# First unit of each later normalised phase computed as a plain fp32 matmul from the raw weights, with the next unit's low split moved into the post-norm

A Trainium2 kernel in raw Bass, reviewed for correctness before it was run.

## The reference

~~~python
import jax
import jax.numpy as jnp
from jax import lax
import numpy as np
D_MODEL = 2048
BATCH = 1
SEQ = 256
DEPTH = 2
CHUNK = 64
Q_BLOCK = 128
EPS = 1e-6
M_HEADS = 4
M_DQK = 128
M_DV = 256
F_HEADS = 8
F_DH = 128
G_HEADS = 4
G_DK = 256
G_DV = 512
G_RANK = 16
G_TAU = 16.0
D_FF = 5632
CONV_W = 3
N_EVEN = (DEPTH + 1) // 2
N_ODD = DEPTH // 2
EVEN_SIZES = (M_HEADS * M_DQK, M_HEADS * M_DQK, M_HEADS * M_DV, M_HEADS * M_DV, 2 * M_HEADS,
              F_HEADS * F_DH, F_HEADS * F_DH, F_HEADS * F_DH, F_HEADS)
EVEN_IN = sum(EVEN_SIZES)
EVEN_OUT = M_HEADS * M_DV + F_HEADS * F_DH
ODD_SIZES = (G_HEADS * G_DK, G_HEADS * G_DK, G_HEADS * G_DV, G_HEADS * G_DV, G_RANK)
ODD_IN = sum(ODD_SIZES)
ODD_OUT = G_HEADS * G_DV
kernel_name = "hybrid_mlstm_fox_gla_convffn_block"
def _split(u, sizes):
    return jnp.split(u, np.cumsum(sizes)[:-1].tolist(), axis=-1)
def rms_norm(x, w):
    xf = x.astype(jnp.float32)
    y = xf * lax.rsqrt(jnp.mean(xf * xf, axis=-1, keepdims=True) + EPS)
    return (y * w.astype(jnp.float32)).astype(x.dtype)
def _to_chunks(a):
    b, t, h = a.shape[:3]
    a = a.reshape((b, t // CHUNK, CHUNK, h) + a.shape[3:])
    return jnp.moveaxis(a, (1, 3), (0, 2))
def _from_chunks(a):
    a = jnp.moveaxis(a, (0, 2), (1, 3))
    b, nc, l, h = a.shape[:4]
    return a.reshape((b, nc * l, h) + a.shape[4:])
def mlstm(q, k, v, i_pre, f_pre):
    b, t, h, dk = q.shape
    dv = v.shape[-1]
    f32 = jnp.float32
    qc = _to_chunks(q.astype(f32) * dk ** -0.5)
    kc = _to_chunks(k.astype(f32))
    vc = _to_chunks(v.astype(f32))
    lfc = _to_chunks(jax.nn.log_sigmoid(f_pre.astype(f32)))
    igc = _to_chunks(i_pre.astype(f32))
    causal = jnp.tril(jnp.ones((CHUNK, CHUNK), dtype=bool))
    def step(carry, inp):
        c_st, n_st, m_st = carry
        qb, kb, vb, lf, ig = inp
        cum = jnp.cumsum(lf, axis=-1)
        dmat = cum[..., :, None] - cum[..., None, :] + ig[..., None, :]
        dmat = jnp.where(causal, dmat, -jnp.inf)
        inter = cum + m_st[..., None]
        m_t = jnp.maximum(inter, jnp.max(dmat, axis=-1))
        s = jnp.einsum("bhtd,bhsd->bhts", qb, kb) * jnp.exp(dmat - m_t[..., None])
        g = jnp.exp(inter - m_t)
        num = (jnp.einsum("bhts,bhsv->bhtv", s, vb)
               + g[..., None] * jnp.einsum("bhtd,bhdv->bhtv", qb, c_st))
        den = jnp.sum(s, axis=-1) + g * jnp.einsum("bhtd,bhd->bht", qb, n_st)
        h_out = num / jnp.maximum(jnp.abs(den), jnp.exp(-m_t))[..., None]
        last = cum[..., -1]
        dec = last[..., None] - cum + ig
        m_new = jnp.maximum(last + m_st, jnp.max(dec, axis=-1))
        ws = jnp.exp(dec - m_new[..., None])
        gs = jnp.exp(last + m_st - m_new)
        c_new = gs[..., None, None] * c_st + jnp.einsum("bhs,bhsd,bhsv->bhdv", ws, kb, vb)
        n_new = gs[..., None] * n_st + jnp.einsum("bhs,bhsd->bhd", ws, kb)
        return (c_new, n_new, m_new), h_out
    init = (jnp.zeros((b, h, dk, dv), f32), jnp.zeros((b, h, dk), f32), jnp.zeros((b, h), f32))
    _, hs = lax.scan(step, init, (qc, kc, vc, lfc, igc))
    return _from_chunks(hs)
def forgetting_attention(q, k, v, f_pre):
    b, t, h, d = q.shape
    cum = jnp.cumsum(jax.nn.log_sigmoid(f_pre.astype(jnp.float32)), axis=1).transpose(0, 2, 1)
    nb = t // Q_BLOCK
    q_blocks = q.reshape(b, nb, Q_BLOCK, h, d).transpose(1, 0, 2, 3, 4)
    cum_blocks = cum.reshape(b, h, nb, Q_BLOCK).transpose(2, 0, 1, 3)
    starts = jnp.arange(nb, dtype=jnp.int32) * Q_BLOCK
    key_pos = jnp.arange(t, dtype=jnp.int32)
    scale = d ** -0.5
    def one_block(args):
        qi, cum_i, start = args
        logits = jnp.einsum("bqhd,bkhd->bhqk", qi, k, preferred_element_type=jnp.float32) * scale
        logits = logits + (cum_i[..., :, None] - cum[..., None, :])
        q_pos = start + jnp.arange(Q_BLOCK, dtype=jnp.int32)
        logits = jnp.where(q_pos[:, None] >= key_pos[None, :], logits, -jnp.inf)
        p = jax.nn.softmax(logits, axis=-1)
        return jnp.einsum("bhqk,bkhd->bqhd", p.astype(v.dtype), v)
    out = lax.map(one_block, (q_blocks, cum_blocks, starts))
    return out.transpose(1, 0, 2, 3, 4).reshape(b, t, h, d)
def gla(q, k, v, log_a):
    b, t, h, dk = q.shape
    dv = v.shape[-1]
    f32 = jnp.float32
    qc = _to_chunks(q.astype(f32) * dk ** -0.5)
    kc = _to_chunks(k.astype(f32))
    vc = _to_chunks(v.astype(f32))
    lac = _to_chunks(log_a.astype(f32))
    causal = jnp.tril(jnp.ones((CHUNK, CHUNK), dtype=bool))[:, :, None]
    def step(s_st, inp):
        qb, kb, vb, la = inp
        cum = jnp.cumsum(la, axis=2)
        diff = cum[:, :, :, None, :] - cum[:, :, None, :, :]
        decay = jnp.exp(jnp.where(causal, diff, -jnp.inf))
        attn = jnp.einsum("bhtd,bhsd,bhtsd->bhts", qb, kb, decay)
        o = (jnp.einsum("bhts,bhsv->bhtv", attn, vb)
             + jnp.einsum("bhtd,bhdv->bhtv", qb * jnp.exp(cum), s_st))
        last = cum[:, :, -1:, :]
        s_new = (jnp.exp(last[:, :, 0, :])[..., None] * s_st
                 + jnp.einsum("bhsd,bhsv->bhdv", kb * jnp.exp(last - cum), vb))
        return s_new, o
    _, os_ = lax.scan(step, jnp.zeros((b, h, dk, dv), f32), (qc, kc, vc, lac))
    return _from_chunks(os_)
def even_mixer(h, w_in, m_gate_b, m_norm_w, fox_f_b, w_out):
    b, t, _ = h.shape
    u = h @ w_in
    mq, mk, mv, mo, mg, fq, fk, fv, ff = _split(u, EVEN_SIZES)
    mg = mg + m_gate_b
    hm = mlstm(mq.reshape(b, t, M_HEADS, M_DQK), mk.reshape(b, t, M_HEADS, M_DQK),
               mv.reshape(b, t, M_HEADS, M_DV), mg[..., :M_HEADS], mg[..., M_HEADS:])
    hm = rms_norm(hm.astype(h.dtype), m_norm_w.reshape(M_HEADS, M_DV))
    hm = hm * jax.nn.sigmoid(mo).reshape(b, t, M_HEADS, M_DV)
    hf = forgetting_attention(fq.reshape(b, t, F_HEADS, F_DH), fk.reshape(b, t, F_HEADS, F_DH),
                              fv.reshape(b, t, F_HEADS, F_DH), ff + fox_f_b)
    y = jnp.concatenate([hm.reshape(b, t, -1), hf.reshape(b, t, -1)], axis=-1)
    return y @ w_out
def odd_mixer(h, w_in, a_w2, a_b, g_norm_w, w_out):
    b, t, _ = h.shape
    u = h @ w_in
    gq, gk, gv, gr, ga = _split(u, ODD_SIZES)
    log_a = jax.nn.log_sigmoid((ga @ a_w2 + a_b).astype(jnp.float32)) / G_TAU
    o = gla(gq.reshape(b, t, G_HEADS, G_DK), gk.reshape(b, t, G_HEADS, G_DK),
            gv.reshape(b, t, G_HEADS, G_DV), log_a.reshape(b, t, G_HEADS, G_DK))
    o = rms_norm(o.astype(h.dtype), g_norm_w.reshape(G_HEADS, G_DV))
    o = o * jax.nn.silu(gr).reshape(b, t, G_HEADS, G_DV)
    return o.reshape(b, t, -1) @ w_out
def conv_ffn(h, w_in, conv_w, conv_b, w_out):
    u = h @ w_in
    u = lax.conv_general_dilated(u, conv_w, window_strides=(1,), padding=((CONV_W - 1, 0),),
                                 dimension_numbers=("NWC", "WIO", "NWC"),
                                 feature_group_count=2 * D_FF) + conv_b
    a, g = jnp.split(u, 2, axis=-1)
    return (a * jax.nn.gelu(g, approximate=True)) @ w_out
def setup_inputs(seed: int = 0) -> dict:
    key = jax.random.key(seed)
    ks = jax.random.split(key, 24)
    nrm = jax.random.normal
    d = D_MODEL
    x = nrm(ks[0], (BATCH, SEQ, d), jnp.float32)
    c = nrm(ks[1], (BATCH, d), jnp.float32)
    ada_w = nrm(ks[2], (DEPTH, d, 6 * d), jnp.float32) * (0.5 * d ** -0.5)
    ada_b = 0.02 * nrm(ks[3], (DEPTH, 6 * d), jnp.float32)
    norm_w = 1.0 + 0.05 * nrm(ks[4], (DEPTH, 4, d), jnp.float32)
    even_in_w = nrm(ks[5], (N_EVEN, d, EVEN_IN), jnp.float32) * d ** -0.5
    i_b = 0.1 * nrm(ks[6], (N_EVEN, M_HEADS), jnp.float32)
    f_b = jnp.linspace(3.0, 6.0, M_HEADS)[None, :] + 0.1 * nrm(ks[7], (N_EVEN, M_HEADS), jnp.float32)
    m_gate_b = jnp.concatenate([i_b, f_b], axis=-1)
    m_norm_w = 1.0 + 0.05 * nrm(ks[8], (N_EVEN, M_HEADS * M_DV), jnp.float32)
    fox_f_b = jnp.linspace(1.0, 4.0, F_HEADS)[None, :] + 0.1 * nrm(ks[9], (N_EVEN, F_HEADS), jnp.float32)
    even_out_w = nrm(ks[10], (N_EVEN, EVEN_OUT, d), jnp.float32) * EVEN_OUT ** -0.5
    odd_in_w = nrm(ks[11], (N_ODD, d, ODD_IN), jnp.float32) * d ** -0.5
    gla_a_w2 = nrm(ks[12], (N_ODD, G_RANK, G_HEADS * G_DK), jnp.float32) * G_RANK ** -0.5
    gla_a_b = 0.1 * nrm(ks[13], (N_ODD, G_HEADS * G_DK), jnp.float32)
    gla_norm_w = 1.0 + 0.05 * nrm(ks[14], (N_ODD, G_HEADS * G_DV), jnp.float32)
    odd_out_w = nrm(ks[15], (N_ODD, ODD_OUT, d), jnp.float32) * ODD_OUT ** -0.5
    ffn_in_w = nrm(ks[16], (DEPTH, d, 2 * D_FF), jnp.float32) * d ** -0.5
    ffn_conv_w = nrm(ks[17], (DEPTH, CONV_W, 1, 2 * D_FF), jnp.float32) * CONV_W ** -0.5
    ffn_conv_b = 0.02 * nrm(ks[18], (DEPTH, 2 * D_FF), jnp.float32)
    ffn_out_w = nrm(ks[19], (DEPTH, D_FF, d), jnp.float32) * D_FF ** -0.5
    return {"x": x, "c": c, "ada_w": ada_w, "ada_b": ada_b, "norm_w": norm_w,
            "even_in_w": even_in_w, "m_gate_b": m_gate_b, "m_norm_w": m_norm_w,
            "fox_f_b": fox_f_b, "even_out_w": even_out_w, "odd_in_w": odd_in_w,
            "gla_a_w2": gla_a_w2, "gla_a_b": gla_a_b, "gla_norm_w": gla_norm_w,
            "odd_out_w": odd_out_w, "ffn_in_w": ffn_in_w, "ffn_conv_w": ffn_conv_w,
            "ffn_conv_b": ffn_conv_b, "ffn_out_w": ffn_out_w}
def reference(x, c, ada_w, ada_b, norm_w, even_in_w, m_gate_b, m_norm_w, fox_f_b, even_out_w,
              odd_in_w, gla_a_w2, gla_a_b, gla_norm_w, odd_out_w, ffn_in_w, ffn_conv_w,
              ffn_conv_b, ffn_out_w):
    cond = jax.nn.silu(c)
    for layer in range(DEPTH):
        mod = (cond @ ada_w[layer] + ada_b[layer])[:, None, :]
        sh_m, sc_m, g_m, sh_f, sc_f, g_f = jnp.split(mod, 6, axis=-1)
        h = rms_norm(x, norm_w[layer, 0]) * (1.0 + sc_m) + sh_m
        j = layer // 2
        if layer % 2 == 0:
            y = even_mixer(h, even_in_w[j], m_gate_b[j], m_norm_w[j], fox_f_b[j], even_out_w[j])
        else:
            y = odd_mixer(h, odd_in_w[j], gla_a_w2[j], gla_a_b[j], gla_norm_w[j], odd_out_w[j])
        x = x + g_m * rms_norm(y, norm_w[layer, 1])
        h = rms_norm(x, norm_w[layer, 2]) * (1.0 + sc_f) + sh_f
        y = conv_ffn(h, ffn_in_w[layer], ffn_conv_w[layer], ffn_conv_b[layer], ffn_out_w[layer])
        x = x + g_f * rms_norm(y, norm_w[layer, 3])
    return x
_drawn_inputs = setup_inputs
def setup_inputs(seed=0):
    import zlib
    import numpy as np
    out = dict(_drawn_inputs(seed))
    spreads = {}
    factors = {'m_norm_w': 4.709, 'gla_a_b': 3.974, 'gla_norm_w': 3.87, 'ffn_conv_b': 3.638}
    for name, (base, spread) in spreads.items():
        noise = np.random.default_rng([zlib.crc32(name.encode()), seed]).standard_normal(out[name].shape)
        drawn = base * np.exp(spread * noise) if base else spread * noise
        out[name] = jnp.asarray(drawn.astype(out[name].dtype))
    for name, factor in factors.items():
        out[name] = (out[name] * factor).astype(out[name].dtype)
    return out
~~~

## The kernel before

This version passed the check below.

Parts that the change does not touch are left out, as marked.

~~~python
from contextlib import ExitStack
import numpy as np
import concourse.bass as bass
from concourse import mybir
F32 = mybir.dt.float32
F32R = mybir.dt.float32r
U8 = mybir.dt.uint8
ALU = mybir.AluOpType
ACT = mybir.ActivationFunctionType
AX_X = mybir.AxisListType.X
P = 128
T = 256
TB = T // P
D = 2048
DK = D // P
EPS = 1e-6
LAYERS = 2
M_HEADS, M_DQK, M_DV = 4, 128, 256
F_HEADS, F_DH = 8, 128
G_HEADS, G_DK, G_DV, G_RANK, G_TAU = 4, 256, 512, 16, 16.0
D_FF = 5632
CONV_W = 3
GATES = 16
UNIT = DK * P
RAW_SLOTS, SPLIT_SLOTS = 4, 2
PIECE = 1024
PIECES = D // P * (D // PIECE)
SECTIONS = 6 * LAYERS
ADA_SLOTS = 2
HEAD_SLOTS = 8
FF_GROUPS = (16, 16, 12)
LEVELS = 8
NEG = -1e30
# ... lines 34 to 60 left out
MQ, MK, MO, FQ, FK = 0, 4, 8, 16, 24
GQ, GK, GR = 0, 8, 16
def plan():
    no, down = (0,) * 4, (1, 2, 2, 1) * 4
    phases = [Phase("gates", 0, 1, 1, (0,)),
# ... lines 66 to 70 left out
              Phase("mixed", 0, 1, 16, (0, 0, 0, 0, 1, 1, 1, 1, 1, 2, 2, 1, 1, 1, 0, 0)),
              Phase("ff_up", 0, 8, 4, (1,) * 4, 0), Phase("ff_down", 0, 1, 16, down, 0),
              Phase("ff_up", 0, 8, 4, (1,) * 4, 1), Phase("ff_down", 0, 1, 16, down, 1),
              Phase("ff_up", 0, 6, 4, (1,) * 4, 2),
              Phase("ff_down", 0, 1, 12, (1, 2, 2, 1, 2, 2, 1, 2, 2, 1, 0, 0), 2),
              Phase("gates", 1, 1, 1, (0,)),
              Phase("columns", 1, 4, 4, (2,) * 4, dest=GQ, side="decay"),
              Phase("values", 1, 2, 8, (0,) * 8, side="gla"),
              Phase("columns", 1, 2, 8, (0,) * 8, dest=GR, side="gla", side0=2),
              Phase("mixed", 1, 1, 16, (0, 0, 0, 0, 0, 1, 1, 1, 1, 1, 1, 1, 1, 0, 0, 0)),
              Phase("ff_up", 1, 8, 4, (1,) * 4, 0), Phase("ff_down", 1, 1, 16, no * 4, 0),
              Phase("ff_up", 1, 8, 4, no, 1), Phase("ff_down", 1, 1, 16, no * 4, 1),
              Phase("ff_up", 1, 6, 4, no, 2), Phase("ff_down", 1, 1, 12, no * 3, 2)]
    state = (0, 0, 2 * PIECES, 0)
    for ph in phases:
        state = ph.place(*state)
        starts_gla = ph.side == "gla" and ph.side0 == 0
        ph.head = int(starts_gla or ph.sums or ph.norms or ph.kind in ("ff_up", "ff_down"))
        if ph.side == "mlstm" or (ph.side == "gla" and ph.kind == "columns"):
            ph.peel = 1
    assert state[2] == SECTIONS * PIECES
    return phases, state[0]
def tail(ph):
    return ((2, 3, 0, 1), (0, 1), MO, ACT.Sigmoid) if ph.layer == 0 else \
        ((0, 1, 2, 3), (0, 1, 2, 3), GR, ACT.Silu)
PHASES, UNITS = plan()
X_PIECES = ((0, 0, 1024), (0, 1024, 1024), (1, 0, 1024), (1, 1024, 512), (1, 1536, 512))
S_Y, S_X = 16, 24
S_R, S_RHO, S_EPS, S_WARM = 64, 66, 68, 69
CHUNKS = D // 512
PAUSE = next(ph for ph in PHASES if ph.side == "gla").a0
V_ADAB = 0
V_NORM = V_ADAB + SECTIONS * DK
V_MNORM = V_NORM + LAYERS * 4 * DK
V_GNORM = V_MNORM + M_HEADS * M_DV // P
V_AB = V_GNORM + G_HEADS * G_DV // P
V_GATEB = V_AB + G_HEADS * G_DK // P
V_COEF = V_GATEB + 1
V_CONV = V_COEF + M_HEADS + F_HEADS
FF_TILES = 2 * D_FF // P
V_END = V_CONV + LAYERS * FF_TILES * (CONV_W + 1)
V_AT = 32 * T
REGION = V_AT + TB * D
OWN = {("ff_up", None): 8, ("columns", "fox"): 6, ("values", "fox"): 12, ("columns", "mlstm"): 14,
       ("values", "gla"): 8, ("columns", "gla"): 8}
# ... lines 116 to 131 left out
def repeat(eng, ph, body):
    at = 0
    while at < ph.bodies:
# ... lines 135 to 142 left out
        else:
            body(at)
            at += 1
def first_body(i):
    return isinstance(i, int) and i == 0
def program(nc, w_dram, ada_dram, c_dram, vec_dram, x_dram, ident_dram, causal_dram, blocks_dram, w2_dram, row_dram,
            out_dram):
    with ExitStack() as ctx:
        def sb(name, shape, dt=F32):
            return ctx.enter_context(nc.sbuf_tensor(name, shape, dt))
        def sem(name):
            return ctx.enter_context(nc.semaphore(name))
# ... lines 155 to 224 left out
        bank = [ctx.enter_context(nc.psum_tensor(f"bank{k}", [P, 512], F32)) for k in range(8)]
# ... lines 226 to 277 left out
        block = ctx.enter_context(nc.Block())
        def unit(ph, i, j):
            return ph.n0 + i * ph.units + j
        def fox_pair(ph, i, j):
            return ph.side0 + (i if ph.units == 4 else j // 4), j % 4
        @block.sync
        def _(sp):
            sp.dma_start(cond[:, :], c_dram.broadcast_to([P, D])).then_inc(s_in["c"], 16)
            def head_load(i, j):
                src = ada_dram[bass.ds(i * HEAD_SLOTS + j, 1)].rearrange("a p n -> p (a n)")
                sp.dma_start(region[:, j * PIECE:(j + 1) * PIECE], src).then_inc(s_head[j], 16)
            for j in range(HEAD_SLOTS):
                head_load(0, j)
            sp.dma_start(vec[:, :], vec_dram).then_inc(s_in["vec"], 16)
            sp.dma_start(x[:, :, :], x_dram).then_inc(s_in["x"], 16)
            sp.dma_start(ident[:, :], ident_dram).then_inc(s_in["ident"], 16)
            with sp.Fori(1, 2 * PIECES // HEAD_SLOTS) as i:
                for j in range(HEAD_SLOTS):
                    sp.wait_ge(s_mac, (i - 1) * HEAD_SLOTS + j + 1)
                    head_load(i, j)
            def load_unit(n, slot):
                src = w_dram[bass.ds(n, 1)].rearrange("a p n -> p (a n)")
                sp.dma_start(raw[:, slot, :], src).then_inc(s_raw[slot], 16)
            def load_piece(a, slot):
                src = ada_dram[bass.ds(a, 1)].rearrange("a p n -> p (a n)")
                sp.dma_start(piece[:, slot, :], src).then_inc(s_piece[slot], 16)
            for n in range(RAW_SLOTS):
                load_unit(n, n)
            for a in range(ADA_SLOTS):
                load_piece(2 * PIECES + a, a)
            sp.dma_start(causal[:, :, :], causal_dram).then_inc(s_in["causal"], 16)
            sp.dma_start(extra[:, :], blocks_dram).then_inc(s_in["blocks"], 16)
            sp.wait_ge(s_lo, RAW_SLOTS + 1)
            load_unit(RAW_SLOTS, 0)
            for ph in PHASES:
                def body(i, ph=ph):
                    k = 0
                    for j in range(ph.units):
                        n = unit(ph, i, j)
                        if not isinstance(n, int) or n + RAW_SLOTS + 1 < UNITS:
                            sp.wait_ge(s_lo, RAW_SLOTS + n + 2)
                            load_unit(n + RAW_SLOTS + 1, (ph.n0 + j + 1) % RAW_SLOTS)
                        if ph.a0 == PAUSE and ph.kind == "mixed" and j == 3:
                            sp.wait_ge(s["gla_stored"], G_HEADS)
                            for more in range(ADA_SLOTS):
                                load_piece(PAUSE + more, more)
                        for _ in range(ph.ada[j]):
                            a = ph.a0 + i * ph.per_body + k
                            if not isinstance(a, int) or not (a + ADA_SLOTS >= SECTIONS * PIECES
                                                              or PAUSE <= a + ADA_SLOTS < PAUSE + ADA_SLOTS):
                                sp.wait_ge(s_mac, a + 1)
                                load_piece(a + ADA_SLOTS, k % ADA_SLOTS)
                            k += 1
                if ph.kind == "gates" and ph.layer == 1:
                    sp.wait_ge(s["mlstm_stored"], 2 + M_HEADS)
                    sp.dma_start(g_w2, w2_dram).then_inc(s["loaded_a_w2"], 16)
                straight = ph.per_body > 0 and ph.a_end in (PAUSE, SECTIONS * PIECES)
                kept, ph.peel = ph.peel, max(ph.peel, int(straight))
                repeat(sp, ph, body)
                ph.peel = kept
            for k, (tb, at, size) in enumerate(X_PIECES):
                sp.wait_ge(s_x, len(X_PIECES) * (2 * LAYERS - 1) + k + 1)
                sp.dma_start(out_dram[:, tb, at:at + size], x[:, tb, at:at + size]).then_inc(s_store, 16)
            sp.wait_ge(s_store, 16 * len(X_PIECES))
        @block.scalar
        def _(sc):
            def split(n, slot, raw_slot, uses):
                sc.wait_ge(s_raw[raw_slot], 16 * uses)
                sc.wait_ge(s_unit, n + 1)
                sc.activation(hi[:, slot, :], raw[:, raw_slot, :], ACT.Copy).then_inc(s_hi, 1)
            def split_next(ph, i, j):
                m = ph.n0 + j + 1
                if isinstance(i, int) and unit(ph, i, j) + 1 >= UNITS:
                    return
                split(unit(ph, i, j) + 1, m % SPLIT_SLOTS, m % RAW_SLOTS,
                      m // RAW_SLOTS + i * (ph.units // RAW_SLOTS) + 1)
            means = Tally(s_mean)
            def root(at_, scale=1.0, bias=0.0):
                sc.wait_ge(s_mean, means.step())
                sc.activation(at_, at_, ACT.Sqrt, bias=bias, scale=scale).then_inc(s_root, 1)
            def token_root(at, size):
                root(stat[:, at:at + size], 1.0 / D, stat[:, S_EPS:S_EPS + 1])
            def square_x(q):
                for k, (tb, at, size) in enumerate(X_PIECES):
                    if q == 0:
                        sc.wait_ge(s_in["x"], 16)
                    else:
                        sc.wait_ge(s_x, len(X_PIECES) * (q - 1) + k + 1)
                    col = S_X + 3 * tb + k - 2 * tb
                    sc.activation(yt[:, tb, at:at + size], x[:, tb, at:at + size], ACT.Square,
                                  accum_out=stat[:, col:col + 1]).then_inc(s_xsq, 1)
                    if k == 1:
                        token_root(S_RHO, 1)
                token_root(S_RHO + 1, 1)
            def pre_norm(ph):
                q = 2 * ph.layer + int(ph.kind == "ff_up")
                sh = 6 * ph.layer + 3 * int(ph.kind == "ff_up")
                def scaled(p):
                    sc.wait_ge(s_tp, 8 * q + p + 1)
                    for kt in (2 * p, 2 * p + 1):
                        i_ = sc.activation(y[:, kt, :], bank[4 + p % 4][:, (kt % 2) * T:(kt % 2 + 1) * T], ACT.Identity,
                                           bias=mod[:, sh, kt:kt + 1], scale=alpha[:, kt:kt + 1])
                    i_.then_inc(s_na, 1)
                def high(p):
                    if p % 2 == 0:
                        sc.wait_ge(s_na, 4 * q + p // 2 + 1)
                    else:
                        sc.wait_ge(s_nv, 4 * q + p // 2 + 1)
                    sc.activation(act[:, 2 * p:2 * p + 2, 0:T], y[:, 2 * p:2 * p + 2, :], ACT.Copy).then_inc(s_hh, 1)
                sc.wait_ge(s_alpha, q + 1)
# ... lines 388 to 397 left out
            def square_y(ph, chunk):
                m = 2 * ph.layer + int(ph.kind == "ff_down")
                for tb in range(TB):
                    if tb == 0:
                        sc.wait_ge(s_yt, CHUNKS * m + chunk + 1)
                    else:
                        sc.wait_ge(s_evac, 2 + ph.t0 + chunk + 1)
                    col = S_Y + CHUNKS * tb + chunk
                    done = TB * (CHUNKS * m + chunk) + tb
# ... lines 407 to 420 left out
            def gate_ln():
                sc.wait_ge(s_evac, 2 + 1)
                sc.activation(gate_t1, gates[:, :], ACT.Abs).then_inc(s["gate_abs_exp"], 1)
                sc.wait_ge(s["gate_abs_exp"], 1)
# ... lines 425 to 546 left out
            def gate_function(ph, c):
                _, gated, gate0, func = tail(ph)
                sc.wait_ge(s_evac, 2 + ph.t0 - (0 if c == gated[-1] else 4))
                at_ = region[:, (gate0 + 4 * c) * T:(gate0 + 4 * c + 4) * T]
                sc.activation(at_, at_, func).then_inc(s["output_gate_ready"], 1)
# ... lines 552 to 554 left out
            def gate_tail(ph):
                if ph.layer == 0:
                    gate_function(ph, 0)
                    sc.wait_ge(s_unit, SPLIT_SLOTS + ph.n0)
                    sc.wait_ge(s["fox_stored"], 2 + F_HEADS)
                    to_act(2)
# ... lines 561 to 564 left out
                else:
                    for c in range(3):
                        gate_function(ph, c)
                    sc.wait_ge(s_unit, SPLIT_SLOTS + ph.n0)
                    gated_to_act(ph, 0)
                    gated_to_act(ph, 1)
# ... lines 571 to 584 left out
            sc.activation(cond[:, :], cond[:, :], ACT.Silu).then_inc(s_cond, 1)
            def gelu(ph, q, slot):
                sc.wait_ge(s_evac, 2 + ph.t0 + 2 * q + 2)
                sc.wait_ge(s_mul, ph.pairs + q + 1)
                sc.activation(gelu_g[:, slot, :], conv_g[:, slot, :], ACT.Gelu_apprx_tanh).then_inc(s_gelu, 1)
            def to_mid(ph, q, slot):
                sc.wait_ge(s_mul, ph.pairs + q + 3)
                sc.activation(flat(mid[:, bass.ds(q, 1), 0:T]), ff_m[:, slot, :], ACT.Copy).then_inc(s_mh, 1)
            for ph in PHASES:
                if ph.norms:
# ... lines 595 to 629 left out
                if ph.kind == "ff_up" and ph.group > 0:
                    sc.wait_ge(s_unit, SPLIT_SLOTS + ph.n0)
                repeat(sc, ph, body)
                last_up = ph
# ... lines 634 to 637 left out
        def _(gp):
            gp.memset(ones[:, :], 1.0).then_inc(s_ones, 1)
            gp.sem_inc(s_mul, 2)
            for ph in PHASES:
# ... lines 642 to 645 left out
                if ph.kind == "values" and ph.layer == 0 and ph.side is None:
                    gp.wait_ge(s_evac, 2 + ph.t0 + ph.tiles)
                    gp.wait_ge(s["gate_columns_ready"], 1)
                    with gp.Fori(0, F_HEADS // 2) as i:
# ... lines 650 to 653 left out
                if ph.side == "mlstm":
                    gp.wait_ge(s_evac, 2 + ph.t0)
                    gp.wait_ge(s["fox_stored"], 2 + F_HEADS)
                    with gp.Fori(0, M_HEADS // 2) as i:
# ... lines 658 to 661 left out
                if ph.side == "gla" and ph.side0 == 0:
                    def stage_values(h, ph=ph):
                        gp.wait_ge(s_evac, 2 + ph.t0 + h + 1)
                        if not first_body(h):
                            gp.wait_ge(s["gla_squares_summed"], h)
                        gp.tensor_copy(g_v, values[:, :, bass.ds(h * G_DV, G_DV)]).then_inc(s["gla_values_staged"], 1)
                    stage_values(0)
                    with gp.Fori(1, G_HEADS) as h:
                        stage_values(h)
                if ph.kind == "ff_up":
                    def body(i, ph=ph):
                        for slot in range(2):
                            p = ph.pairs + 2 * i + slot + 1
                            at_ = bass.ds(2 * i + slot, 1)
                            gp.wait_ge(s_gelu, p)
                            gp.tensor_tensor(ff_m[:, slot, :], conv_a[:, slot, :], gelu_g[:, slot, :],
                                             ALU.mult).then_inc(s_mul, 1)
                            gp.wait_ge(s_mh, p)
                            gp.tensor_tensor(flat(mid[:, at_, T:2 * T]), ff_m[:, slot, :],
                                             flat(mid[:, at_, 0:T].bitcast(F32)), ALU.subtract).then_inc(s_mid, 1)
                    repeat(gp, ph, body)
        @block.vector
        def _(ve):
            own = Tally(s_v)
            roots = Tally(s_root)
            def mine():
                ve.wait_ge(s_v, own.at)
            def split(n, slot, raw_slot):
                ve.wait_ge(s_hi, n + 1)
                ve.tensor_tensor(lo[:, slot, :], raw[:, raw_slot, :], hi[:, slot, :].bitcast(F32),
                                 ALU.subtract).then_inc(s_lo, 1)
            def split_next(ph, i, j):
                m = ph.n0 + j + 1
                if isinstance(i, int) and unit(ph, i, j) + 1 >= UNITS:
                    return
                split(unit(ph, i, j) + 1, m % SPLIT_SLOTS, m % RAW_SLOTS)
            def summed(src, half, at_):
                return ve.scalar_tensor_tensor(out=src, in0=src, scalar=1.0, in1=cond[:, half * PIECE:(half + 1) * PIECE],
                                               op0=ALU.mult, op1=ALU.mult, accum_out=part[:, bass.ds(at_, 1)])
            def close_section(sec):
                two = part[:, sec % 2 * PIECES:(sec % 2 + 1) * PIECES].rearrange("p (k two) -> p k two", two=2)
                ve.wait_ge(s_mac, (sec + 1) * PIECES)
                ve.tensor_tensor(mod[:, sec, :], two[:, :, 0], two[:, :, 1], ALU.add).then_inc(s_pair, 1)
                ve.wait_ge(s_pair, sec + 1)
                ve.tensor_tensor(mod[:, sec, :], mod[:, sec, :], vec[:, V_ADAB + sec * DK:V_ADAB + (sec + 1) * DK],
                                 ALU.add).then_inc(s_mod, 1)
            def rstd(dst, src, width):
                mean(dst, src, width)
                rooted(dst)
            def mean(dst, src, width):
                ve.tensor_scalar(dst, src, 1.0 / width, EPS, ALU.mult, ALU.add).then_inc(s_mean, 1)
            def rooted(dst):
                ve.wait_ge(s_root, roots.step())
                ve.reciprocal(dst, dst).then_inc(s_v, own.tick())
                mine()
            def norm_weight(layer, part):
                scl = 6 * layer + 3 * part + 1
                w = V_NORM + (4 * layer + 2 * part) * DK
                ve.wait_ge(s_mod, scl + 1)
                ve.scalar_tensor_tensor(out=alpha[:, :], in0=mod[:, scl, :], scalar=1.0, in1=vec[:, w:w + DK],
                                        op0=ALU.add, op1=ALU.mult).then_inc(s_alpha, 1)
            def x_sum(q, tb):
# ... lines 724 to 730 left out
            def pre_norm(ph):
                q = 2 * ph.layer + int(ph.kind == "ff_up")
                sh = 6 * ph.layer + 3 * int(ph.kind == "ff_up")
                def scaled(p):
                    ve.wait_ge(s_tp, 8 * q + p + 1)
                    for kt in (2 * p, 2 * p + 1):
                        i_ = ve.tensor_scalar(y[:, kt, :], bank[4 + p % 4][:, (kt % 2) * T:(kt % 2 + 1) * T],
                                              alpha[:, kt:kt + 1], mod[:, sh, kt:kt + 1], ALU.mult, ALU.add)
                    i_.then_inc(s_nv, 1)
                def low(p):
                    ve.wait_ge(s_hh, 8 * q + p + 1)
                    ve.tensor_tensor(act[:, 2 * p:2 * p + 2, T:2 * T], y[:, 2 * p:2 * p + 2, :],
                                     act[:, 2 * p:2 * p + 2, 0:T].bitcast(F32), ALU.subtract).then_inc(s_act, 1)
                ve.wait_ge(s_alpha, q + 1)
                for p in (1, 3):
# ... lines 746 to 759 left out
            def gamma_to_rows(ph):
                m = 2 * ph.layer + int(ph.kind == "ff_down")
                ve.wait_ge(s_gt, m + 1)
                ve.tensor_copy(gamma_rows, bank[4][0:DK, 0:P]).then_inc(s_rows, 1)
            def by_gamma(ph, chunk, first=0, last=TB):
                m = 2 * ph.layer + int(ph.kind == "ff_down")
# ... lines 766 to 772 left out
            def post_norm(ph, between):
                last = ph is PHASES[-1]
                m = 2 * ph.layer + int(ph.kind == "ff_down")
                r = stat[:, S_R:S_R + TB]
                by_gamma(ph, CHUNKS - 1, 0, 1)
                ve.wait_ge(s_ysq, TB * CHUNKS * (m + 1))
                ve.tensor_reduce(r, split2(stat[:, S_Y:S_Y + TB * CHUNKS]), AX_X, ALU.add).then_inc(s_mean, 1)
                by_gamma(ph, CHUNKS - 1, 1, 2)
                between()
                rooted(r)
                ve.wait_ge(s_yg, (CHUNKS + 1) * (m + 1))
                for k, (tb, at, size) in enumerate(X_PIECES):
                    if k == 3 and not last:
                        x_sum(m + 1, 0)
                    x_at = x[:, tb, at:at + size]
                    ve.scalar_tensor_tensor(out=x_at, in0=yt[:, tb, at:at + size], scalar=r[:, tb:tb + 1], in1=x_at,
                                            op0=ALU.mult, op1=ALU.add).then_inc(s_x, 1)
                if not last:
                    x_diag(m + 1, 0)
                    x_sum(m + 1, 1)
                    x_diag(m + 1, 1)
            def gate_rows_ready():
                ve.wait_ge(s["gate_log_ready"], 1)
                ve.scalar_tensor_tensor(out=gate_t2, in0=gates[:, :], scalar=0.0, in1=gate_t1, op0=ALU.min,
                                        op1=ALU.subtract).then_inc(s_v, own.tick())
                mine()
                ve.wait_ge(s["masks_ready"], 1)
                ve.tensor_tensor_scan(gate_rows, ones[0:GATES, :], gate_t2, 0.0, ALU.mult, ALU.add)\
                  .then_inc(s_v, own.tick())
                mine()
                ve.tensor_copy(gate_rows[0:M_HEADS, :], gates[0:M_HEADS, :]).then_inc(s["gate_rows_ready"], 1)
            def row_of(k, head):
                ve.wait_ge(s["gate_rows_ready"], 1)
                return ve.tensor_scalar(row(k), gate_rows, vec[0:GATES, bass.ds(V_COEF + head, 1)], None, ALU.mult)
            def before_split(ph, i, j):
                if ph.side == "fox":
                    pair, r = fox_pair(ph, i, j)
                    if r == 0:
                        for k in range(2):
                            row_of(k, M_HEADS + 2 * pair + k).then_inc(s["fox_row_ready"], 1)
# ... lines 813 to 815 left out
                if ph.side == "gla":
                    h = ph.side0 + i
                    if j == 0:
                        if first_body(h):
                            ve.wait_ge(s_mac, PAUSE)
                        else:
# ... lines 822 to 943 left out
            def after_evac(ph, i, j):
# ... lines 945 to 957 left out
                if ph.side == "decay" and j == 3:
                    ve.wait_ge(s["gla_gate_log_steps"], 3 * i + 3)
                    ve.scalar_tensor_tensor(out=g_decay(i), in0=g_decay(i), scalar=0.0, in1=g_abs, op0=ALU.min,
                                            op1=ALU.subtract).then_inc(s["gla_decays_ready"], 1)
            def gate(ph, c):
                gate0 = tail(ph)[2]
# ... lines 964 to 1023 left out
                eight_pieces(0)
                if sec > 0:
                    ve.wait_ge(s_in["ident"], 16)
                    x_sum(0, 0)
                    x_diag(0, 0)
                    x_sum(0, 1)
                    x_diag(0, 1)
                    ve.wait_ge(s_in["vec"], 16)
                    close_section(0)
                with ve.Fori(1, trips) as i:
                    eight_pieces(i)
            split(0, 0, 0)
            split_next(PHASES[0], 0, 0)
            close_section(1)
            norm_weight(0, 0)
            for ph in PHASES:
                if ph.norms:
                    pre_norm(ph)
                    if ph is not PHASES[0]:
                        split_next(ph, 0, 0)
                if ph.kind == "values" and ph.layer == 0 and ph.side is None:
                    gate_rows_ready()
                if ph.side == "fox" and ph.side0 == 0:
                    ve.wait_ge(s["gate_transposed"], 1)
                    ve.tensor_copy(stat[:, 32:32 + TB * GATES], bank[7][:, 0:TB * GATES])\
                      .then_inc(s["gate_columns_ready"], 1)
                if ph.kind == "mixed":
                    gate_tail(ph)
                if ph.kind == "ff_down" and ph.sums:
                    gate_weight(ph.layer, 1)
                late_gamma = (8, 9, 13) if ph.kind == "mixed" else (7, 8, 10)
                def body(i, ph=ph, late_gamma=late_gamma):
                    k = 0
                    def sum_piece(k):
                        a = ph.a0 + i * ph.per_body + k
                        first = isinstance(a, int) and a % PIECES == 0
                        if first and (k > 0 or ph.side == "mlstm" or not first_body(i)):
                            close_section(a // PIECES - 1)
                        ve.wait_ge(s_piece[k % ADA_SLOTS],
# ... lines 1063 to 1065 left out
                    for j in range(ph.units):
                        before_split(ph, i, j)
                        if not (ph.norms and first_body(i) and j == 0):
                            split_next(ph, i, j)
                        after_split(ph, i, j)
# ... lines 1071 to 1089 left out
                        if complete:
                            ve.wait_ge(s_unit, SPLIT_SLOTS + n + 1)
                        if ph.tokens and complete:
                            at_ = bass.ds(ph.dest + (i * ph.tiles + tile) * 512, 512)
                            for tb in range(TB):
# ... lines 1095 to 1101 left out
                                if ph.sums and tb == 0:
                                    i_.then_inc(s_yt, 1)
                            i_.then_inc(s_evac, 1)
                        elif ph.kind == "gates":
                            bias = vec[0:GATES, V_GATEB:V_GATEB + 1] if ph.layer == 0 else 0.0
                            ve.tensor_scalar(gates[:, :], tile_ps[0:GATES], bias, None, ALU.add).then_inc(s_evac, 1)
                        elif ph.kind == "columns":
                            ve.tensor_copy(region[:, bass.ds((ph.dest + ph.units * i + j) * T, T)], tile_ps)\
                              .then_inc(s_evac, 1)
                        elif ph.kind == "ff_up":
                            slot, is_g = j // 2, j % 2
# ... lines 1113 to 1115 left out
                            if not is_g:
                                ve.wait_ge(s_mul, (ph.pairs + slot + 1) + 2 * i)
                            ve.tensor_scalar(out_, tile_ps, vec[:, bass.ds(ch + 2, 1)], vec[:, bass.ds(ch + 3, 1)],
                                             ALU.mult, ALU.add).then_inc(s_v, own.tick())
# ... lines 1120 to 1124 left out
                            ve.scalar_tensor_tensor(out=out_[:, 2:T], in0=tile_ps[:, 0:T - 2],
                                                    scalar=vec[:, bass.ds(ch, 1)], in1=out_[:, 2:T],
                                                    op0=ALU.mult, op1=ALU.add).then_inc(s_evac, 1)
                        after_evac(ph, i, j)
                        for more in range(1, ph.ada[j]):
# ... lines 1130 to 1153 left out
        def _(pe):
            def x_block(p, kt, tb):
                at = (kt % 2) * T + tb * P
                return pe.matmul(bank[4 + p % 4][:, at:at + P], x[:, tb, kt * P:(kt + 1) * P], diag[:, tb, :],
# ... lines 1158 to 1163 left out
            def x_first_transposes(q):
                for tb in range(TB):
                    pe.wait_ge(s_diag, TB * q + tb + 1)
                    for kt in range(DK // 2):
                        i_ = x_block(kt // 2, kt, tb)
                        if tb == TB - 1 and kt % 2 == 1:
                            i_.then_inc(s_tp, 1)
            def x_transposes(q, p):
                if p % 2 == 0:
                    pe.wait_ge(s_na, 4 * q + (p - 4) // 2 + 1)
                else:
                    pe.wait_ge(s_nv, 4 * q + (p - 4) // 2 + 1)
                for kt in (2 * p, 2 * p + 1):
                    for tb in range(TB):
                        i_ = x_block(p, kt, tb)
                i_.then_inc(s_tp, 1)
            def transposes(dst, src):
                for tb, sb_ in ((0, 0), (1, 0), (1, 1)):
                    i_ = pe.transpose(dst[:, sb_ * T + tb * P:sb_ * T + (tb + 1) * P],
# ... lines 1183 to 1252 left out
            def decay_work(ph, i, j):
                if j == 0:
                    pe.wait_ge(s["loaded_a_w2"], 16)
                    pe.wait_ge(s_evac, 2 + ph.t0)
                    if not first_body(i):
                        pe.wait_ge(s["gla_gate_log_steps"], 3 * i)
# ... lines 1259 to 1298 left out
            for ph in PHASES:
                if ph.norms:
# ... lines 1301 to 1304 left out
                    for p in (4, 5):
                        x_transposes(q, p)
                if ph.side == "fox" and ph.side0 == 0:
                    pe.wait_ge(s["gate_rows_ready"], 1)
# ... lines 1309 to 1311 left out
                    i_.then_inc(s["gate_transposed"], 1)
                def columns(ph, i, j, slot):
                    pe.wait_ge(s_evac, ph.t0 + i * ph.tiles + j + 1)
                    dst = bank[2 * ((ph.t0 + j) % 2)][:, 0:T]
                    for at in range(DK):
                        kt = at
                        if first_body(i) and j == 0 and ph.norms and kt % 2 == 0:
                            q = 2 * ph.layer + int(ph.kind == "ff_up")
                            if kt in (2, 4):
                                x_transposes(q, 5 + kt // 2)
                            pe.wait_ge(s_act, 8 * q + kt // 2 + 1)
                        if ph.side == "gla" and at == DK // 2:
                            gla_midway(ph, i, j)
                        w_hi, w_lo = hi[:, slot, kt * P:(kt + 1) * P], lo[:, slot, kt * P:(kt + 1) * P]
                        pe.matmul(dst, w_hi, act[:, kt, 0:T], start=at == 0, stop=False)
                        pe.matmul(dst, w_hi, act[:, kt, T:2 * T], start=False, stop=False)
                        i_ = pe.matmul(dst, w_lo, act[:, kt, 0:T], start=False, stop=at == DK - 1)
                    return i_
                def tokens(ph, i, j, slot):
                    tile, group, opens, closes = ph.token_unit(j)
                    tile_no = ph.t0 + tile
                    src = mid if ph.kind == "ff_down" else act
                    if opens:
                        pe.wait_ge(s_evac, ph.t0 + i * ph.tiles + tile + 1)
                    if ph.kind == "mixed" and first_body(i) and tile == 0:
                        pe.wait_ge(s["gated_lo_ready"], 4 * ph.layer + j // 2 + 1)
                    for q in range(4):
                        kt = 4 * group + q
                        if ph.kind == "ff_down" and first_body(i) and tile == 0:
                            pe.wait_ge(s_mid, ph.pairs - FF_GROUPS[ph.group] + kt + 1)
                        if ph.side == "gla" and q == 2:
                            gla_midway(ph, i, j)
                        w_hi, w_lo = hi[:, slot, q * 512:(q + 1) * 512], lo[:, slot, q * 512:(q + 1) * 512]
                        for tb in range(TB):
                            dst = bank[2 * (tile_no % 2) + tb][:, :]
                            x_hi = src[:, kt, tb * P:(tb + 1) * P]
                            x_lo = src[:, kt, T + tb * P:T + (tb + 1) * P]
                            pe.matmul(dst, x_hi, w_hi, start=opens and q == 0, stop=False)
                            pe.matmul(dst, x_hi, w_lo, start=False, stop=False)
                            i_ = pe.matmul(dst, x_lo, w_hi, start=False, stop=closes and q == 3)
                    return i_
                def body(i, ph=ph):
                    for j in range(ph.units):
                        slot = (ph.n0 + j) % SPLIT_SLOTS
                        pe.wait_ge(s_lo, RAW_SLOTS + unit(ph, i, j) + 1)
                        (tokens if ph.tokens else columns)(ph, i, j, slot).then_inc(s_unit, 1)
                        if ph.side is not None:
                            {"fox": fox_work, "mlstm": mlstm_work, "decay": decay_work, "gla": gla_work}[ph.side](ph, i, j)
                        if ph.kind == "mixed" and ph.layer == 1 and j == 1:
                            gla_sums(G_HEADS)
                        if ph.sums and j == 1:
                            pe.wait_ge(s_gamma, 2 * ph.layer + int(ph.kind == "ff_down") + 1)
                            pe.transpose(bank[4][0:DK, 0:P], gamma[:, :], ident[:, :]).then_inc(s_gt, 1)
                if ph.side == "decay":
                    ph.head = ph.bodies
                repeat(pe, ph, body)
def columns_unit(w, cols):
    return w[:, cols].reshape(-1, P, P).transpose(1, 0, 2).reshape(P, -1)
def values_units(w):
    return w.reshape(4, 4, P, -1, 512).transpose(3, 0, 2, 1, 4).reshape(-1, P, UNIT)
def row_units(w):
    return w.reshape(-1, 4, P, w.shape[1] // 512, 512).transpose(3, 0, 2, 1, 4).reshape(w.shape[1] // 512, -1, P, UNIT)
def per_channel(v):
    return v.reshape(-1, P).T
def kernel(x, c, ada_w, ada_b, norm_w, even_in_w, m_gate_b, m_norm_w, fox_f_b, even_out_w, odd_in_w, gla_a_w2,
# ... lines 1377 to 1465 left out
    aps = [nc.dram_tensor(k, v.shape, mybir.dt.from_np(v.dtype), kind="ExternalInput").ap()
           for k, v in arrays.items()]
    row = nc.dram_tensor("gamma_scratch", (1, D), F32, kind="Internal").ap()
    out = nc.dram_tensor("x_out", (P, TB, D), F32, kind="ExternalOutput").ap()
# ... lines 1470 to 1473 left out
~~~

## The change

After each post-norm the tensor engine waits for the high and low halves of the normalised activations before it can start the next phase. The change runs the first unit of the three later normalised phases as a one-pass-per-tile fp32 matmul of `raw` against `y`, so it can start as soon as each pair of `y` tiles is scaled. That unit needs no weight split, so the scalar and vector engines only advance `s_hi` and `s_lo` for it. The low split of the following unit is cut into two halves in the vector engine's post-norm, the first between `x_diag` and `x_sum` and the second after the last `x_diag`.

~~~diff
--- before.py
+++ after.py
@@ -93,8 +93,9 @@
 def tail(ph):
     return ((2, 3, 0, 1), (0, 1), MO, ACT.Sigmoid) if ph.layer == 0 else \
         ((0, 1, 2, 3), (0, 1, 2, 3), GR, ACT.Silu)
 PHASES, UNITS = plan()
+PLAIN_UNITS = {ph.n0 for ph in PHASES[1:] if ph.norms}
 X_PIECES = ((0, 0, 1024), (0, 1024, 1024), (1, 0, 1024), (1, 1024, 512), (1, 1536, 512))
 S_Y, S_X = 16, 24
 S_R, S_RHO, S_EPS, S_WARM = 64, 66, 68, 69
 CHUNKS = D // 512
@@ -315,8 +316,10 @@
                     for j in range(ph.units):
                         n = unit(ph, i, j)
                         if not isinstance(n, int) or n + RAW_SLOTS + 1 < UNITS:
                             sp.wait_ge(s_lo, RAW_SLOTS + n + 2)
+                            if isinstance(n, int) and n + 1 in PLAIN_UNITS:
+                                sp.wait_ge(s_unit, SPLIT_SLOTS + n + 2)
                             load_unit(n + RAW_SLOTS + 1, (ph.n0 + j + 1) % RAW_SLOTS)
                         if ph.a0 == PAUSE and ph.kind == "mixed" and j == 3:
                             sp.wait_ge(s["gla_stored"], G_HEADS)
                             for more in range(ADA_SLOTS):
@@ -347,8 +350,11 @@
                 sc.activation(hi[:, slot, :], raw[:, raw_slot, :], ACT.Copy).then_inc(s_hi, 1)
             def split_next(ph, i, j):
                 m = ph.n0 + j + 1
                 if isinstance(i, int) and unit(ph, i, j) + 1 >= UNITS:
+                    return
+                if isinstance(i, int) and unit(ph, i, j) + 1 in PLAIN_UNITS:
+                    sc.sem_inc(s_hi, 1)
                     return
                 split(unit(ph, i, j) + 1, m % SPLIT_SLOTS, m % RAW_SLOTS,
                       m // RAW_SLOTS + i * (ph.units // RAW_SLOTS) + 1)
             means = Tally(s_mean)
@@ -693,9 +699,19 @@
             def split_next(ph, i, j):
                 m = ph.n0 + j + 1
                 if isinstance(i, int) and unit(ph, i, j) + 1 >= UNITS:
                     return
+                if isinstance(i, int) and unit(ph, i, j) + 1 in PLAIN_UNITS:
+                    ve.sem_inc(s_lo, 1)
+                    return
                 split(unit(ph, i, j) + 1, m % SPLIT_SLOTS, m % RAW_SLOTS)
+            def split_half(n, half):
+                at = slice(half * UNIT // 2, (half + 1) * UNIT // 2)
+                slot, raw_slot = n % SPLIT_SLOTS, n % RAW_SLOTS
+                ve.wait_ge(s_hi, n + 1)
+                i_ = ve.tensor_tensor(lo[:, slot, at], raw[:, raw_slot, at], hi[:, slot, at].bitcast(F32), ALU.subtract)
+                if half == 1:
+                    i_.then_inc(s_lo, 1)
             def summed(src, half, at_):
                 return ve.scalar_tensor_tensor(out=src, in0=src, scalar=1.0, in1=cond[:, half * PIECE:(half + 1) * PIECE],
                                                op0=ALU.mult, op1=ALU.mult, accum_out=part[:, bass.ds(at_, 1)])
             def close_section(sec):
@@ -788,10 +804,12 @@
                     ve.scalar_tensor_tensor(out=x_at, in0=yt[:, tb, at:at + size], scalar=r[:, tb:tb + 1], in1=x_at,
                                             op0=ALU.mult, op1=ALU.add).then_inc(s_x, 1)
                 if not last:
                     x_diag(m + 1, 0)
+                    split_half(ph.end + 1, 0)
                     x_sum(m + 1, 1)
                     x_diag(m + 1, 1)
+                    split_half(ph.end + 1, 1)
             def gate_rows_ready():
                 ve.wait_ge(s["gate_log_ready"], 1)
                 ve.scalar_tensor_tensor(out=gate_t2, in0=gates[:, :], scalar=0.0, in1=gate_t1, op0=ALU.min,
                                         op1=ALU.subtract).then_inc(s_v, own.tick())
@@ -1038,10 +1056,8 @@
             norm_weight(0, 0)
             for ph in PHASES:
                 if ph.norms:
                     pre_norm(ph)
-                    if ph is not PHASES[0]:
-                        split_next(ph, 0, 0)
                 if ph.kind == "values" and ph.layer == 0 and ph.side is None:
                     gate_rows_ready()
                 if ph.side == "fox" and ph.side0 == 0:
                     ve.wait_ge(s["gate_transposed"], 1)
@@ -1326,8 +1342,23 @@
                         pe.matmul(dst, w_hi, act[:, kt, 0:T], start=at == 0, stop=False)
                         pe.matmul(dst, w_hi, act[:, kt, T:2 * T], start=False, stop=False)
                         i_ = pe.matmul(dst, w_lo, act[:, kt, 0:T], start=False, stop=at == DK - 1)
                     return i_
+                def first_columns(ph):
+                    q = 2 * ph.layer + int(ph.kind == "ff_up")
+                    pe.wait_ge(s_evac, ph.t0 + 1)
+                    pe.wait_ge(s_raw[ph.n0 % RAW_SLOTS], 16 * (ph.n0 // RAW_SLOTS + 1))
+                    dst = bank[2 * (ph.t0 % 2)][:, 0:T]
+                    for kt in range(DK):
+                        if kt in (2, 4):
+                            x_transposes(q, 5 + kt // 2)
+                        if kt % 2 == 0:
+                            p = kt // 2
+                            pe.wait_ge(s_nv if p % 2 else s_na, 4 * q + p // 2 + 1)
+                        i_ = pe.matmul(dst, raw[:, ph.n0 % RAW_SLOTS, kt * P:(kt + 1) * P], y[:, kt, :], start=kt == 0,
+                                       stop=kt == DK - 1)
+                    i_.then_inc(s_unit, 1)
+                    pe.wait_ge(s_act, 8 * q + 8)
                 def tokens(ph, i, j, slot):
                     tile, group, opens, closes = ph.token_unit(j)
                     tile_no = ph.t0 + tile
                     src = mid if ph.kind == "ff_down" else act
@@ -1352,8 +1383,11 @@
                     return i_
                 def body(i, ph=ph):
                     for j in range(ph.units):
                         slot = (ph.n0 + j) % SPLIT_SLOTS
+                        if first_body(i) and j == 0 and ph.n0 in PLAIN_UNITS:
+                            first_columns(ph)
+                            continue
                         pe.wait_ge(s_lo, RAW_SLOTS + unit(ph, i, j) + 1)
                         (tokens if ph.tokens else columns)(ph, i, j, slot).then_inc(s_unit, 1)
                         if ph.side is not None:
                             {"fox": fox_work, "mlstm": mlstm_work, "decay": decay_work, "gla": gla_work}[ph.side](ph, i, j)
~~~

## The check

The check is the build for the chip, then a run in the instruction-level simulator with its race detector on. The run must end, and the outputs must be finite and agree with the reference within bounds. The ways it can end:

A. it passes
B. a data race: two accesses to the same memory (SBUF, PSUM or DRAM) that nothing orders, a PSUM bank conflict among them
C. a semaphore race: a wait that different increments can meet, or an increment or clear that is not ordered with a wait and can change what the wait sees
D. deadlock or hang: instructions wait on each other for ever, whether the build finds the cycle, the simulator stops, or the run times out
E. NaN or inf turns up in an output or on the way
F. wrong values: finite, but they differ from the reference by more than the check allows
G. a read of memory that was never written or still holds another tile's data, or an access out of bounds
H. the build refuses the kernel: no space, an operand or instruction that the hardware rules do not allow, or a check of the builder such as low-precision accumulation
I. the chip stops the program with an error

## The review, before the run

Call a plain unit N. The three values of N follow `mixed` of layer 0, the last `ff_down` of layer 0, and `mixed` of layer 1. Each of those phases has one body, so `i` and `n` should be Python integers there and every `isinstance` guard should fire.

**raw slot of N.** PE now reads it directly after `pe.wait_ge(s_raw[...], 16 * (ph.n0 // RAW_SLOTS + 1))`, which is the right use count. The next DMA into that slot is unit N+4, issued at n = N-1. The added `sp.wait_ge(s_unit, SPLIT_SLOTS + n + 2)` asks for N+3, which is reached when unit N finishes. Safe. SP stalls there, but unit N needs nothing that SP still has to load.

**y.** PE waits for `s_na` or `s_nv` at `4*q + p//2 + 1`, the same counts that `high` and `x_transposes` use. Units N+1 onward still see `s_act` at 8q+8. Later writers of `y` follow `s_unit`. Safe.

**PSUM.** `first_columns` uses the same bank and `s_evac` count as `columns`. The transposes stay in banks 4 to 7. Start and stop flags are right. Safe.

**Layout, dtype and numerics.** `raw` has the layout of `hi`. Plain fp32 should be no less accurate than the three-term product. The halves are columns 0:1024 and 1024:2048.

**split_half.** If `ph.end` is exclusive, `ph.end + 1` is N+1, the unit formerly split after `pre_norm`. It waits for `s_hi` at N+2. Only the second half increments `s_lo`; completion on the vector engine is in order, and the code relies on that elsewhere. The scalar engine must produce hi(N+1) before the last root in `square_x`, since that root needs `x_sum(m+1, 1)`, which now comes after the first half. That placement is in omitted lines. If it came later, the kernel would deadlock.

**Totals of s_hi and s_lo.** Each unit still adds one to each. After N+1, `s_hi` is N+2 and `s_lo` is 4+N+2, as PE and SP expect. The totals are right; the order is the doubt.

**Order of the bare increments.** This deserves the least trust. In `mixed`, the scalar engine at j = 14 issues the activation for unit N-1 with `.then_inc(s_hi, 1)`. At j = 15 it reaches `sc.sem_inc(s_hi, 1)`. No visible line makes it wait for that activation in between.

The PSUM page of the Trainium skill says an increment on a sequencer-only instruction follows the dispatch of earlier engine work, not its completion. The ScalarE page gives about 186 ns + 0.833 ns per element for an immediate-operand activation, so 2048 columns take roughly 1.9 µs. The bare increment can come much sooner.

Vector's split of N-1 waits for `s_hi >= N`. Activations through N-2 have given N-1. The last count can come from the activation of N-1 or from the bare increment. In the second case vector subtracts a `hi` slot that is still being written.

`ve.sem_inc(s_lo, 1)` has the same shape. The `tensor_tensor` of N-1 is issued at j = 14 and the bare increment at j = 15. Unit 14 completes no tile, and its late-gamma work is at 8, 9 and 13, so no visible wait separates them. PE's wait for unit N-1 and SP's wait at n = N-2 both ask for 4+N. Either can pass early, so PE may read a partial `lo` and SP may overwrite a `raw` slot still being read.

The old presets such as `gp.sem_inc(s_mul, 2)` come before any engine increment of their semaphore, so they never met this. Attaching the count to an engine instruction, or waiting for the previous split first, would close it. If the race detector counts bare increments as ordered with earlier engine work, the change passes. Otherwise the ambiguous wait should be reported before, or together with, the data race on `hi`.

Chances: A 0.34, B 0.17, C 0.36, D 0.07, E 0.01, F 0.02, G 0.01, H 0.01, I 0.01.

Forecast: C

## The result

The version failed with a semaphore race.

~~~text
SemaphoreRace: Activation (I-2145) increments semaphore 104:hi_ready from 65 to 66 and is not ordered after DVE (I-5362)'s wait for it >= 64, which can be met by Activation (I-2141) (incremented it to 64) and also by this update: on hardware the wait may pass after either.
~~~

## The repair

A later version passed the same check. Against the failing version:

~~~diff
--- before.py
+++ after.py
@@ -347,18 +347,19 @@
             def split(n, slot, raw_slot, uses):
                 sc.wait_ge(s_raw[raw_slot], 16 * uses)
                 sc.wait_ge(s_unit, n + 1)
                 sc.activation(hi[:, slot, :], raw[:, raw_slot, :], ACT.Copy).then_inc(s_hi, 1)
             def split_next(ph, i, j):
                 m = ph.n0 + j + 1
                 if isinstance(i, int) and unit(ph, i, j) + 1 >= UNITS:
                     return
                 if isinstance(i, int) and unit(ph, i, j) + 1 in PLAIN_UNITS:
+                    sc.wait_ge(s_hi, ph.n0 + j + 1)
                     sc.sem_inc(s_hi, 1)
                     return
                 split(unit(ph, i, j) + 1, m % SPLIT_SLOTS, m % RAW_SLOTS,
                       m // RAW_SLOTS + i * (ph.units // RAW_SLOTS) + 1)
             means = Tally(s_mean)
             def root(at_, scale=1.0, bias=0.0):
                 sc.wait_ge(s_mean, means.step())
                 sc.activation(at_, at_, ACT.Sqrt, bias=bias, scale=scale).then_inc(s_root, 1)
             def token_root(at, size):
@@ -695,18 +696,19 @@
             def split(n, slot, raw_slot):
                 ve.wait_ge(s_hi, n + 1)
                 ve.tensor_tensor(lo[:, slot, :], raw[:, raw_slot, :], hi[:, slot, :].bitcast(F32),
                                  ALU.subtract).then_inc(s_lo, 1)
             def split_next(ph, i, j):
                 m = ph.n0 + j + 1
                 if isinstance(i, int) and unit(ph, i, j) + 1 >= UNITS:
                     return
                 if isinstance(i, int) and unit(ph, i, j) + 1 in PLAIN_UNITS:
+                    ve.wait_ge(s_lo, RAW_SLOTS + ph.n0 + j + 1)
                     ve.sem_inc(s_lo, 1)
                     return
                 split(unit(ph, i, j) + 1, m % SPLIT_SLOTS, m % RAW_SLOTS)
             def split_half(n, half):
                 at = slice(half * UNIT // 2, (half + 1) * UNIT // 2)
                 slot, raw_slot = n % SPLIT_SLOTS, n % RAW_SLOTS
                 ve.wait_ge(s_hi, n + 1)
                 i_ = ve.tensor_tensor(lo[:, slot, at], raw[:, raw_slot, at], hi[:, slot, at].bitcast(F32), ALU.subtract)
                 if half == 1:
~~~

## Which parts matter

Each of these was run through the same check:

- only the part of the repair at lines 356 to 356 (from `sc.sem_inc(s_hi, 1)`) of the failing version: failed with a semaphore race ("SemaphoreRace: DVE (I-5372) increments semaphore 105:lo_ready from 69 to 70 and is not ordered after SP (I-607)'s wait for it >= 68, which can be met by DVE (I-5365) (incremented it to 68) and also by this update: on hardware the wait may pass after either.")
- only the part of the repair at lines 704 to 704 (from `ve.sem_inc(s_lo, 1)`) of the failing version: failed with a semaphore race, as before

## Why

**The lines.** The fault is the two bare increments that stand in for the missing split of a plain unit: `sc.sem_inc(s_hi, 1)` and `ve.sem_inc(s_lo, 1)`. Each follows splits on the same engine that raise the same semaphore with `.then_inc`. No printed line makes the bare increment wait until those splits have finished.

**The unit numbers.** The size constants give layer 0 one gates unit, 32 column units and 16 value units before `mixed`, so `mixed` covers units 49 to 64. The first plain unit is 65. At j = 15 (unit 64), `split_next` takes the new branch and raises `s_hi` from 65 to 66, which are the numbers in the message.

**The `s_hi` race.** Vector's wait for 64 is `ve.wait_ge(s_hi, n + 1)` for unit 63, meant to be met by the activation of unit 63.

- The last wait before the activation of unit 64 is `sc.wait_ge(s_unit, n + 1)`, that is 65. PE's count starts at `SPLIT_SLOTS`, so 65 says that units up to 62 are finished.
- Unit 62 needed its `lo`, which needed its `hi`. So only 63 increments of `s_hi` are certain when the scalar engine reaches the bare increment.
- The activations of units 63 and 64 may both still be unfinished. If the bare increment passes them, it makes the 64th count. Vector may then subtract a `hi` slot that is not yet written.

The same early count could also meet the wait for 65, which belongs to unit 64.

**The `s_lo` race.** The run with only the scalar part of the repair shows it. Unit 65's bare increment raises `s_lo` from 69 to 70, since `RAW_SLOTS` is 4. SP's `sp.wait_ge(s_lo, RAW_SLOTS + n + 2)` is 68 at n = 62. It is meant to show that the split of unit 63 is over before unit 67 is loaded into the same raw slot, because 67 and 63 are both 3 modulo 4. Only 67 is certain (unit 62's `lo`), so an early bare increment can supply the 68th. PE's wait for unit 63 asks for 68 as well.

**The repair.** `sc.wait_ge(s_hi, ph.n0 + j + 1)` is 65 at this place, so the activation of unit 64 must have counted before the bare increment can run. `ve.wait_ge(s_lo, RAW_SLOTS + ph.n0 + j + 1)` is 69 and does the same for the `lo` split of unit 64. With each in place, no wait for 65 or 69 or below can be met by the bare increment. This is a real ordering on completion, and it does not merely silence the check. Neither wait can deadlock on itself, because each asks only for splits already issued on its own engine.

Both lines are needed. With the scalar one alone the race on `s_lo` is reported; with the vector one alone the run fails as before.

**Not involved.** `split_half`, `first_columns`, SP's added `s_unit` wait and the moved split are unchanged in the passing version.

**Not settled.** The two later plain units go through the same code, but no message names them. The runs do not show whether the early count would have let a wrong value through in the simulator.

## On a chip

It could do harm on a chip. The PSUM page of the Trainium skill states that an increment on a sequencer-only instruction waits only for earlier work to be dispatched, so a bare increment could release vector onto a half-written `hi`, PE onto a half-written `lo`, or SP to overwrite a raw slot in use. That `sem_inc` is such an instruction is inferred from its form and the tool message, and how often it would win the race on a chip was not run.

## The review in hindsight

The review chose the right letter, narrowly over a pass, and named both bare increments as the likeliest fault. The deciding step was to ask what makes the scalar engine wait for the previous activation before `sc.sem_inc(s_hi, 1)`, and to find no such line. The second of the two fixes it suggested, "waiting for the previous split first", is the repair.

One count was too generous. The review wrote that "Activations through N-2 have given N-1", which takes the activation of unit 63 as finished. That was not checked against `sc.wait_ge(s_unit, n + 1)`: for unit 64 it shows only that units up to 62 are done. Two splits can be outstanding, so the first ambiguous wait is for 64, not 65. On `s_lo` it likewise named only the waits for 4+N = 69, SP's at n = N-2 among them. Those can pass early too, but the tool names an earlier one, 68, which is SP's wait at n = 62.

Its deadlock doubt about the order of `split_half` and the last root is closed by the later version, which keeps that order and passes.

## What to carry to other kernels

When a step of a counted pipeline is skipped and its semaphore is raised by a bare increment, check that on the same engine a wait or an explicit drain first covers its own earlier increments of that semaphore. Right totals are not enough, because the bare increment can arrive before work that was issued ahead of it. Count how many earlier increments are certain at that point from the waits alone; several may still be outstanding, so more than one consumer's wait can be met too early. Apply the check to each engine that skips, since here repairing one left the other racing.
